# A change to a kernel

A Trainium2 kernel in raw Bass. Each change is traced through the code before it is run; then its result is given, and at the end why.

## The inputs

From the reference program:

~~~python
D_MODEL = 1024
BATCH = 1
SEQ = 256
DEPTH = 1
A_HEADS = 4
A_HEAD_DIM = 128
A_WIDTH = A_HEADS * A_HEAD_DIM
A_CHUNK = 128
B_WIDTH = 512
B_KERNEL = 31
C_HEADS = 8
C_NOPE = 64
C_ROPE = 32
C_QK_DIM = C_NOPE + C_ROPE
C_VDIM = 64
C_Q_RANK = 384
C_KV_RANK = 256
Q_BLOCK = 128
ROPE_THETA = 10000.0
N_BRANCHES = 3
N_EXPERTS = 16
EXPERT_FF = 1536
CAPACITY_FACTOR = 2
EPS = 1e-6
IN_SIZES = (
    A_WIDTH,
    A_WIDTH,
    A_WIDTH,
    A_WIDTH,
    4 * A_HEADS,
    2 * B_WIDTH,
    C_Q_RANK,
    C_KV_RANK,
    C_ROPE,
    N_BRANCHES * D_MODEL,
)
IN_WIDTH = int(sum(IN_SIZES))
IN_OFFSETS = tuple(int(o) for o in np.cumsum(IN_SIZES)[:-1])
DEPTH_2 = 2
N_A = DEPTH_2 // 2
N_B = DEPTH_2 - N_A
CHUNK = 128
D_GATE = D_MODEL
N_GROUPS = 8
GROUP_DIM = D_GATE // N_GROUPS
N_HEADS = 8
HEAD_DIM = 64
V_DIM = 2 * HEAD_DIM
QK_WIDTH = N_HEADS * 2 * HEAD_DIM
V_WIDTH = N_HEADS * V_DIM
D_FF = int(math.ceil(8 * D_MODEL / 3 / 256) * 256)
_drawn_inputs = setup_inputs
def setup_inputs(seed=0):
    out = dict(first_inputs(seed))
    for name, value in second_inputs(seed + 1).items():
        if name != "x":
            out[name + "_2"] = value
    return out
def setup_inputs(seed=0):
    import zlib
    import numpy as np
    out = dict(_drawn_inputs(seed))
    spreads = {}
    factors = {'a_norm_g': 25.452,
     'conv_ln_g': 19.686,
     'conv_ln_b': 19.896,
     'cq_norm_g': 8.0,
     'ckv_norm_g': 8.0,
     'q_norm_g': 8.0,
     'k_norm_g': 5.775,
     'a_v_norm_2': 66.96,
     'b_norm_2': 11.618,
     'b_lambda_2': 6.084,
     'b_subln_2': 95.764,
     'conv_b': 3.9,
     'ffn_norm_g': 8.0,
     'a_b_sp_2': 23.208,
     'ffn_norm_2': 3.753,
     'a_norm_2': 6.074,
     'kv_norm_2': 2.894}
    for name, (base, spread) in spreads.items():
        noise = np.random.default_rng([zlib.crc32(name.encode()), seed]).standard_normal(out[name].shape)
        drawn = base * np.exp(spread * noise) if base else spread * noise
        out[name] = __import__('jax').numpy.asarray(drawn.astype(out[name].dtype))
    for name, factor in factors.items():
        out[name] = (out[name] * factor).astype(out[name].dtype)
    return out
~~~

## The kernel

This version passes the check below. Parts that the changes do not touch are left out, as marked.

~~~python
import math
from contextlib import ExitStack
import concourse.bass as bass
from concourse import mybir
F32 = mybir.dt.float32
F32R = mybir.dt.float32r
ALU = mybir.AluOpType
ACT = mybir.ActivationFunctionType
AX = mybir.AxisListType
P = 128
SEQ = 256
T = SEQ // P
# ... lines 13 to 24 left out
N_EXP, E_FF = 16, 1536
# ... lines 26 to 63 left out
class Stream:
    def __init__(self, ctx, nc, name, ring, hi_bufs, lo_bufs, width=2048):
        self.width = width
        self.ring, self.slots, self.hi_bufs, self.lo_bufs = ring, ring.shape[1], hi_bufs, lo_bufs
        self.hi = self.lo = None
        self.landed = [ctx.enter_context(nc.semaphore(f"{name}_landed{i}")) for i in range(self.slots)]
# ... lines 70 to 72 left out
        self.used = ctx.enter_context(nc.semaphore(f"{name}_used"))
# ... lines 74 to 94 left out
    def load(self, sp, g):
        if g >= self.slots:
            sp.wait_ge(*self.lows[g - self.slots])
        for off, nk, n, src in self.pieces[g]:
            if self.pitch[g] is None:
                dst = self.ring[:, g % self.slots, off:off + nk * n].rearrange("p (k n) -> p k n", n=n)
            else:
                dst = self.ring[:, g % self.slots, 0:nk * self.pitch[g]].rearrange("p (k n) -> p k n", k=nk)[:, :, off:off + n]
            sp.dma_start(dst, src).then_inc(self.landed[g % self.slots], 16)
    def split_hi(self, act, g):
# ... lines 105 to 107 left out
        act.wait_ge(self.landed[g % self.slots], self.arrive[g])
        if g >= self.hi_bufs:
            act.wait_ge(self.used, g - self.hi_bufs + 1)
        act.activation(self.hi[:, g % self.hi_bufs, 0:n], self.ring[:, g % self.slots, 0:n],
                       ACT.Copy).then_inc(self.hi_ready, 1)
    def split_lo(self, eng, g):
# ... lines 114 to 117 left out
        if g >= self.lo_bufs and self.lo_bufs < self.hi_bufs:
            eng.wait_ge(self.used, g - self.lo_bufs + 1)
        eng.tensor_tensor(self.lo[:, g % self.lo_bufs, 0:n], self.ring[:, g % self.slots, 0:n],
# ... lines 121 to 130 left out
def dense_granule(pe, st, g, outs, hi, lo, k0, n, first, last, turned=None, part=None):
# ... lines 132 to 142 left out
    if end == nk:
        mm.then_inc(st.used, 1)
# ... lines 145 to 158 left out
def turn_tokens(pe, m, src, banks, some=range(DC // 2)):
# ... lines 160 to 182 left out
def row(m, name):
    a, n = ROWS[name]
    return m.rows[:, a:a + n]
# ... lines 186 to 188 left out
def mixer(nc, m, I):
    with ExitStack() as ctx:
        def sb(name, shape, dt=F32):
            return ctx.enter_context(nc.sbuf_tensor("sb_" + name, shape, dt))
        def sem(name):
            return ctx.enter_context(nc.semaphore(name))
        ring = m.mid[:, :].rearrange("p (s n) -> p s n", s=6)
        st = Stream(ctx, nc, "mix", ring[:, :, :], 5, 5, GRAN)
# ... lines 197 to 233 left out
        def early(*shape):
# ... lines 235 to 237 left out
            view = m.ring[:, used_up[0]:used_up[0] + n]
# ... lines 239 to 243 left out
        def late_room(*shape):
# ... lines 245 to 247 left out
            view = m.ring2[0:shape[0], used2[0]:used2[0] + n]
# ... lines 249 to 255 left out
        assert used2[0] == SLOT
# ... lines 257 to 305 left out
        x_in, const_in, rows_in, scale_ready = sem("x_in"), sem("const_in"), sem("rows_in"), sem("scale_ready")
        xhi_ready, xlo_ready = sem("xhi_ready"), sem("xlo_ready")
        dve_step, pool_step = sem("mix_dve_step"), sem("mix_pool_step")
        z_act, z_dve = sem("z_act"), sem("z_dve")
        gates_ready, fabs_ready, fexp_ready, logl_ready = (sem(s) for s in ("gates_ready", "fabs_ready", "fexp_ready", "logl_ready"))
        logf_ready, fcum_ps, ir_ready, irow_ps, irow_ready = (
            sem(s) for s in ("logf_ready", "fcum_ps", "ir_ready", "irow_ps", "irow_ready"))
        csum_ready, crstd_ready, cnorm_ready, cturn_ps, chi_ready, clo_ready = (
            sem(s) for s in ("csum_ready", "crstd_ready", "cnorm_ready", "cturn_ps", "chi_ready", "clo_ready"))
        pad_ready, sig_ready, u_ready, uturn_ps, upad_ready, conv_step = (
            sem(s) for s in ("pad_ready", "sig_ready", "u_ready", "uturn_ps", "upad_ready", "conv_step"))
        ctok_ps, bvar_ready, brstd_ready, bn_ready, bturn_ps, silu_ready, ybhi, yblo = (
            sem(s) for s in ("ctok_ps", "bvar_ready", "brstd_ready", "bn_ready", "bturn_ps", "silu_ready", "ybhi", "yblo"))
        qsq_ready, ksq_ready, hss_ready, hrs_ready, qrope_ready, krope_ready, kh_ready = (
            sem(s) for s in ("qsq_ready", "ksq_ready", "hss_ready", "hrs_ready", "qrope_ready", "krope_ready", "kh_ready"))
        qk_ps, qkT_ready, ib_ps, mneg_ready, decay_ready, emt_ready, score_ps, amat_ready, amT_ps, amT_ready, h_ps, hsum_ready, hrstd_ready, hn_ready, hturn_ps, yahi, yalo = (
            sem(s) for s in ("qk_ps", "qkT_ready", "ib_ps", "mneg_ready", "decay_ready", "emt_ready", "score_ps",
                             "amat_ready", "amT_ps", "amT_ready", "h_ps", "hsum_ready", "hrstd_ready", "hn_ready",
                             "hturn_ps", "yahi", "yalo"))
        cqk_ps, cT_ready, cs_ps, cmx_ready, cexp_ready, prT_ps, prT_ready, co_ps, otok_ready, cturned_ps, ychi, yclo = (
            sem(s) for s in ("cqk_ps", "cT_ready", "cs_ps", "cmx_ready", "cexp_ready", "prT_ps",
                             "prT_ready", "co_ps", "otok_ready", "cturned_ps", "ychi", "yclo"))
        merged_ready, mturn_ps, xnT_act, xnT_dve, x0_squared, x1_ready = (
            sem(s) for s in ("merged_ready", "mturn_ps", "xnT_act", "xnT_dve", "x0_squared", "x1_ready"))
        m.mixer_sems = range(st.landed[0].num, x1_ready.num + 1)
        slots = [(name, i) for name in order for i in range(len(blocks[name]))]
        slots.sort(key=lambda s: blocks[s[0]][s[1]][0])
        at_slot = {s: g for g, s in enumerate(slots)}
# ... lines 334 to 354 left out
        for w in range(C_HEADS // 2):
            for s, off in enumerate(spacing):
                put("v", 3, f"c{s + 1}", w, 6 * w + off)
            put("v", 3, "c2b", w, 6 * w + 1, second=True)
        for h in range(A_HEADS):
            for s, off in enumerate(spacing):
# ... lines 361 to 380 left out
        for g, (name, i) in enumerate(slots):
# ... lines 382 to 399 left out
        parity = {name: i % 2 for i, name in enumerate(order)}
# ... lines 401 to 430 left out
        def _(sp):
            sp.dma_start(m.x[:, :, :], I["x"][0].rearrange("(t p) d -> p t d", p=P)).then_inc(x_in, 16)
            for g in range(n_gran):
                st.load(sp, g)
                if g == LOOK - 1:
                    first = P + 8
                    sp.dma_start(m.consts[:, first:], I["c_consts"][:, first:]).then_inc(rows_in, 16)
                    sp.dma_start(m.rows[:, :], I["v_rows"]).then_inc(rows_in, 16)
                    sp.dma_start(sel[:, :, :], I["c_sel"]).then_inc(rows_in, 16)
                    sp.dma_start(m.wr[:, :, :], I["w_router"][0].rearrange("(k p) n -> p k n", p=P)).then_inc(m.wr_in, 16)
                if g in EARLY_AT:
                    if g == EARLY_AT[0]:
                        sp.wait_ge(yalo, A_HEADS)
                        sp.wait_ge(yclo, C_HEADS // 2)
                        sp.wait_ge(conv_step, 4 * B_TAPS)
                        sp.wait_ge(qrope_ready, 1)
                        sp.dma_start(m.rows[:, 0:CAP], I["c_late"][:, 3 * P:]).then_inc(m.late_in, 16)
                    load_expert(sp, m, I, 0, EARLY_AT.index(g))
            for i in range(RING, RING + 2):
                if i == RING:
                    sp.wait_ge(yblo, 4)
                elif i == RING + 1:
                    sp.wait_ge(merged_ready, 2)
                load_expert(sp, m, I, 0, i)
            load_down(sp, m, I, 0, 0)
            sp.wait_ge(*st.lows[max(g for g in range(n_gran) if g % st.slots < st.slots // 2)])
# ... lines 457 to 465 stand in the diff
            act.dma_start(m.consts[:, 0:first], I["c_consts"][:, 0:first]).then_inc(const_in, 16)
            act.dma_start(m.cols[:, :], I["v_cols"]).then_inc(const_in, 16)
            act.wait_ge(pad_ready, 1)
            act.activation(csm[:, 0, 0, 0:1], upad[:, 0, 0:1], ACT.Copy)
            act.wait_ge(const_in, 32)
            norm_hi_act(act, m, 0, NB4, xhi, col(m, "mix"), xhi_ready, 0, range(0, 2))
            st.split_hi(act, 0)
            norm_hi_act(act, m, 0, NB4, xhi, col(m, "mix"), xhi_ready, 0, range(2, 4))
            st.split_hi(act, 1)
            norm_hi_act(act, m, 0, NB4, xhi, col(m, "mix"), xhi_ready, 0, range(4, DC))
            for g in range(2, LOOK):
                st.split_hi(act, g)
            norm_act(act, m, 0)
            act.wait_ge(scale_ready, 1)
            act.wait_ge(m.sumsq_ready, T)
            for what, v in steps:
                if what == "split":
                    st.split_hi(act, v)
                elif what == "evac" and v not in by_dve:
                    b = zbanks(v)
                    n = blocks[v][0][3]
                    act.wait_ge(st.used, last_gran(v) + 1)
# ... lines 488 to 565 left out
                elif what == "m1b":
                    act.wait_ge(mneg_ready, v + 1)
                    for j, (a, n) in enumerate(parts):
# ... lines 569 to 609 left out
                elif what == "b5":
                    act.wait_ge(st.used, last_gran("gt5") + 1)
# ... lines 612 to 634 left out
        def _(pe):
# ... lines 636 to 638 left out
            for what, v in steps:
                if what == "gran":
# ... lines 641 to 659 left out
                    turned_at = {"u0": (xlo_ready, range(1, DC + 1)), "out0": (xlo_ready, range(DC + 1, 2 * DC + 1))}.get(name)
# ... lines 661 to 836 left out
        def _(dve):
# ... lines 838 to 865 left out
            for tab, name in enumerate(("q_g", "k_g")):
                g1, g2 = (row(m, name)[:, C_NOPE + a * 16:C_NOPE + (a + 1) * 16].unsqueeze(1).to_broadcast([P, T, 16]) for a in range(2))
                for i, (trig, g) in enumerate((("cos", g1), ("sin", g2), ("cos", g2), ("sin", g1))):
                    dve.tensor_tensor(turns[:, tab, i, :, :], const(m, trig).rearrange("p (t f) -> p t f", t=T), g, ALU.mult)
            link(dve.tensor_tensor(qk_gain[:, :], col(m, "q_nope"), col(m, "k_nope"), ALU.mult))
            for what, v in steps:
                if what == "split":
                    st.split_lo(dve, v)
                elif what == "evac" and v in ("u0", "u1"):
                    b, j = zbanks(v), int(v[1])
                    dve.wait_ge(st.used, last_gran(v) + 1)
# ... lines 877 to 887 left out
                elif what == "evac" and v in by_dve:
                    b = zbanks(v)
                    dve.wait_ge(st.used, last_gran(v) + 1)
# ... lines 891 to 998 left out
                elif what == "m1":
# ... lines 1000 to 1002 left out
                    for j, (a, n) in enumerate(parts):
# ... lines 1004 to 1012 left out
                elif what == "m2":
                    dve.wait_ge(score_ps, v + 1)
                    dve.wait_ge(emt_ready, v + 1)
                    for j, (a, n) in enumerate(parts):
# ... lines 1017 to 1121 left out
                    pool.tensor_tensor(hst[:, 2, :], hst[:, 1, :], m.half[:, 0:T], ALU.pow).then_inc(hrstd_ready, 1)
                elif what == "b2":
                    pool.wait_ge(bvar_ready, 1)
                    link(pool.tensor_scalar(bvar[:, :], bmv[:, :, 1], EPS, None, ALU.add))
                    pool.tensor_tensor(brstd[:, :], bvar[:, :], m.half[:, 0:T], ALU.pow).then_inc(brstd_ready, 1)
            pool.wait_ge(m.sumsq_ready, 2 * T)
            link(pool.tensor_tensor(m.sumsq[:, :], m.sumsq2[:, 0, :], m.sumsq2[:, 1, :], ALU.add))
            norm_pool(pool, m, 1)
J = P // CAP
FJ = E_FF // J
FB = FJ // P
GK = 2
SLOT = GK * E_FF
RING, RING2, MID = 4, 3, 2
NGU = 8
EARLY = NGU
NS = NGU + 2
PAIRS = (0, 2, 4, 6)
# ... lines 1140 to 1148 stand in the diff
        room = m.ring
    elif u < RING + RING2:
        room, u = m.ring2, u - RING
    elif u < RING + RING2 + MID:
        room, u = m.mid, u - RING - RING2
# ... lines 1154 to 1169 stand in the diff
        return expert_unit(m, NGU if last else HOME[NGU])[:, o * D:(o + 1) * D]
    return m.e_ring[:, (o - FB) * D:(o - FB + 1) * D]
def turn_hidden(dve, m):
    return dve.transpose(m.hT[:, :, :].rearrange("p b (j c) -> p (b j) c", c=CAP), m.sg[:, :].rearrange("c (p o) -> c o p", o=J * FB))
def load_down(sp, m, I, e, i):
    src = I["w_e_down"][0, e, :, :].rearrange("(p o) n -> p (o n)", p=P)
    if i == 0:
        sp.dma_start(expert_unit(m, HOME[NGU]), src[:, 0:SLOT]).then_inc(m.e_landed[NGU], 16)
    else:
        sp.dma_start(m.e_ring[:, 0:3 * SLOT], src[:, SLOT:]).then_inc(m.e_landed[NGU + 1], 16)
def load_last_rows(sp, m, I, e, i):
    src = I["w_e_down"][0, e, :, :].rearrange("(p o) n -> p (o n)", p=P)
    split = (FB - 1) * J * D
    if i == 0:
        sp.dma_start(expert_unit(m, NGU), src[:, 0:SLOT]).then_inc(m.e_landed[NGU], 16)
        sp.dma_start(m.e_ring[:, 0:split - SLOT], src[:, SLOT:split]).then_inc(m.e_landed[NGU], 16)
    else:
        sp.dma_start(m.e_ring[:, split - SLOT:3 * SLOT], src[:, split:]).then_inc(m.e_landed[NGU + 1], 16)
def experts(nc, m, I, st):
    with ExitStack() as ctx:
        def sb(name, shape, dt=F32):
            return ctx.enter_context(nc.sbuf_tensor("sb_" + name, shape, dt))
        def sem(name):
            return ctx.enter_context(nc.semaphore(name))
# ... lines 1194 to 1196 left out
        LAST = N_EXP - 1
        xn = sb("xn", [P, DC, T, P])
        late = m.rows[:, 0:CAP]
# ... lines 1200 to 1210 left out
        landed = m.e_landed
        smx_ready, exp_ready, aff_ready, affT_ps, rank_ready, rank_ps, hot0_ready, gather_ps, hot_ready, hotg_ready, xn_ready = (
            sem(s) for s in ("smx_ready", "exp_ready", "aff_ready", "affT_ps", "rank_ready", "rank_ps", "hot0_ready", "gather_ps",
                             "hot_ready", "hotg_ready", "xn_ready"))
        dve_step = sem("e_dve_step")
        used, xgs_ready, hotgs_ready, g_ps, gs_ready, sg_ready, h_ready, hT_ready, y0_ps, y_act, y_dve, scattered = (
            sem(s) for s in ("e_used", "xgs_ready", "hotgs_ready", "g_ps", "gs_ready", "sg_ready", "h_ready", "hT_ready",
                             "y0_ps", "y_act", "y_dve", "scattered"))
        gain = col(m, "ffn_pk")
        def by_rows(x):
            return x.rearrange("p (q k) -> p k q", k=DC)
        block = ctx.enter_context(nc.Block())
        @block.sync
        def _(sp):
            def load(e, i):
                sp.wait_ge(used, e * NS + (i + 1 - NS))
                if i < NGU:
                    load_expert(sp, m, I, e, i)
                else:
                    load_down(sp, m, I, e, i - NGU)
            def load_pairs(e, pairs):
                for i in pairs:
# ... lines 1233 to 1244 stand in the diff
            load_pairs(LAST, PAIRS[0:3])
            sp.wait_ge(used, LAST * NS + (NGU + 1 - NS))
            for i in range(NGU - 2, NGU):
                load_expert(sp, m, I, LAST, i, i)
            sp.wait_ge(used, LAST * NS)
            for i in range(2):
                load_last_rows(sp, m, I, LAST, i)
        @block.scalar
        def _(act):
            act.wait_ge(smx_ready, 1)
            for t in range(T):
                ins = act.activation(aff[:, t, :], ps[:, LOGIT, t * N_EXP:(t + 1) * N_EXP], ACT.Exp,
                                     bias=smx[:, 1, t:t + 1], scale=m.rstd[:, t:t + 1], accum_out=ssum[:, 0, t:t + 1])
            ins.then_inc(exp_ready, 1)
            for t in range(T):
                act.activation(xn[:, :, t, :], by_rows(m.x[:, t, :]), ACT.Copy, scale=m.rstd[:, t:t + 1]).then_inc(xn_ready, 1)
            def hidden(e):
                act.wait_ge(used, e * NS + 4)
                act.activation(sg[:, :], ps[:, GATE, 0:FJ], ACT.Silu).then_inc(sg_ready, 1)
# ... lines 1264 to 1268 left out
            hidden(0)
            out(0)
            with act.Fori(1, LAST) as e:
                hidden(e)
                out(e)
            hidden(LAST)
        @block.tensor
        def _(pe):
# ... lines 1277 to 1283 left out
            for t, h in ((1, 1), (0, 0), (0, 1)):
                start_sum(t, h)
            for h in range(WARM):
                pe.matmul(ps[:, GATE, :], m.ident, m.x[:, 0, 0:BANK], start=True, stop=True)
            pe.wait_ge(rank_ready, 1)
            for t in range(T):
                mm = pe.transpose(ps[:, RANK, t * N_EXP:(t + 1) * N_EXP], rank[:, t * P:(t + 1) * P], m.ident[0:N_EXP, 0:N_EXP])
            mm.then_inc(rank_ps, 1)
            def gather(e):
                pe.wait_ge(hot0_ready, e + 1)
                for c in range(DC):
                    for t in range(T):
                        mm = pe.matmul(ps[:, UP, SEQ + c * CAP:SEQ + (c + 1) * CAP], xn[:, c, t, :], hot0[:, t, :],
                                       start=t == 0, stop=t == T - 1)
                mm.then_inc(gather_ps, 1)
            pe.wait_ge(xn_ready, T)
            gather(0)
            def scatter(h):
                for t in range(T):
# ... lines 1303 to 1317 stand in the diff
                            mm = pe.matmul(ps[j * CAP:(j + 1) * CAP, GATE if i < 4 else UP, 0:FJ], xgs[:, k, :],
                                           rows[:, q * E_FF + j * FJ:q * E_FF + (j + 1) * FJ],
                                           start=i in (turn[0], RING) and q == 0, stop=i in (turn[-1], NGU - 1) and q == GK - 1)
                    mm.then_inc(used, 1)
            def out(e):
                pe.wait_ge(h_ready, e + 1)
                gather(e + 1)
                pe.wait_ge(hotgs_ready, e + 1)
                for t in range(T):
                    mm = pe.transpose(ps[:, UP, t * P:(t + 1) * P], hotgs[:, t, :, :].rearrange("p j c -> p (j c)"), m.ident)
                mm.then_inc(g_ps, 1)
                pe.wait_ge(hT_ready, e + 1)
                for i, rows in ((NGU, range(0, FB)), (NGU + 1, range(FB, J * FB))):
                    pe.wait_ge(landed[i], e * 16 + 16)
                    for h in range(2):
                        for o in rows:
                            b, j = o // J, o % J
                            mm = pe.matmul(ps[j * CAP:(j + 1) * CAP, DOWN[h], :], hT[:, b, j * CAP:(j + 1) * CAP],
                                           down_rows(m, o)[:, h * BANK:(h + 1) * BANK], start=b == 0, stop=b == FB - 1)
                        if i == NS - 1 and h == 0:
                            mm.then_inc(y0_ps, 1)
                    mm.then_inc(used, 1)
                pe.wait_ge(gs_ready, e + 1)
                pe.wait_ge(y_act, e + 1)
                scatter(0)
                pe.wait_ge(y_dve, e + 1)
# ... lines 1344 to 1350 stand in the diff
                out(e)
            hidden(LAST, pairs=PAIRS[0:3])
        @block.vector
        def _(dve):
            n_step = [0]
            def link(ins):
                n_step[0] += 1
                ins.then_inc(dve_step, 1)
                dve.wait_ge(dve_step, n_step[0])
            dve.wait_ge(m.rstd_ready, 2)
            link(dve.tensor_reduce(smx[:, 0, :], ps[:, LOGIT, 0:T * N_EXP].rearrange("p (t e) -> p t e", t=T), AX.X, ALU.max))
            dve.scalar_tensor_tensor(smx[:, 1, :], smx[:, 0, :], -1.0, m.rstd[:, :], ALU.mult, ALU.mult).then_inc(smx_ready, 1)
            dve.wait_ge(exp_ready, 1)
            link(dve.reciprocal(ssum[:, 1, :], ssum[:, 0, :]))
            for t in range(T):
                dve.tensor_scalar(aff[:, t, :], aff[:, t, :], ssum[:, 1, t:t + 1], None, ALU.mult).then_inc(aff_ready, 1)
            dve.wait_ge(affT_ps, 1)
            src = ps[0:N_EXP, AFF, 0:SEQ]
# ... lines 1369 to 1395 left out
            def hidden(e):
                dve.wait_ge(sg_ready, e + 1)
                dve.wait_ge(used, e * NS + NGU)
                dve.tensor_tensor(hs[:, :], ps[:, UP, 0:FJ], sg[:, :], ALU.mult).then_inc(h_ready, 1)
            def out(e):
# ... lines 1401 to 1404 left out
                dve.wait_ge(used, e * NS + NS)
                dve.tensor_copy(ysb[:, BANK:], ps[:, DOWN[1], :]).then_inc(y_dve, 1)
            hidden(0)
            out(0)
            with dve.Fori(1, LAST) as e:
                hidden(e)
                out(e)
            hidden(LAST)
        @block.gpsimd
        def _(pool):
# ... lines 1415 to 1424 left out
            with pool.Fori(0, N_EXP - 1) as e:
# ... lines 1426 to 1429 left out
def second_stream(m, ctx, nc, I):
    st = Stream(ctx, nc, "net", m.ring[:, :].rearrange("p (s n) -> p s n", n=2048), 3, 3)
# ... lines 1432 to 1462 left out
def add_to_x(dve, m, st, at, name, banks, h, done=None):
    dve.wait_ge(st.used, at[name][-1] + 1)
# ... lines 1465 to 1469 left out
def gmlp(nc, m, I, st, at, use):
    with ExitStack() as ctx:
        def sb(name, shape, dt=F32):
            return ctx.enter_context(nc.sbuf_tensor("sb_" + name, shape, dt))
        def sem(name):
            return ctx.enter_context(nc.semaphore(name))
        ps = m.ps
        def room(u, n=0):
            return expert_unit(m, u)[:, n:n + 2 * D]
        ut, vt = (room(u).rearrange("p (t d) -> p t d", t=T) for u in (NGU + 1, NGU + 2))
        wsp = room(NGU - 1)[:, 0:D].rearrange("p (q s) -> p q s", q=G_GROUPS)
        gain = room(NGU - 1)[:, D:]
        bst, bmv, bvar, brs = sb("g_bst", [P, T, 2, 6]), sb("g_bmv", [P, T, 2]), sb("g_bvar", [P, T]), sb("g_brs", [P, T])
        tmp = room(NGU + 3).rearrange("p (q t d) -> p q t d", q=G_GROUPS, t=T)
        wsp_in, gain_in, wsp_ready = sem("wsp_in"), sem("gain_in"), sem("wsp_ready")
        z_act, var_ready, rs_ready, v_ready, sp_ps, mix_ready, mixT_ps, mhi, mlo, out_read = (
            sem(s) for s in ("g_z_act", "g_var_ready", "g_rs_ready", "g_v_ready", "sp_ps", "g_mix_ready", "g_mixT_ps",
                             "g_mhi", "g_mlo", "g_out_read"))
        dve_step, tmp_ready = sem("g_dve_step"), sem("g_tmp_ready")
        xhi_ready, xlo_ready = sem("g_xhi_ready"), sem("g_xlo_ready")
        hT_ready, g_ps, gs_ready, y_ps, y_act, y_dve, sum_ps, x_act, x_dve = (
            sem(s) for s in ("g_hT_ready", "g_g_ps", "g_gs_ready", "g_y_ps", "g_y_act", "g_y_dve", "g_sum_ps",
                             "g_x_act", "g_x_dve"))
        GATE, UP, DOWN = 4, 5, (6, 7)
        LAST = N_EXP - 1
# ... lines 1495 to 1503 left out
        def _(sp):
            for g in range(st.slots):
                st.load(sp, g)
            sp.dma_start(wsp[:, :, :], I["w_spT"]).then_inc(wsp_in, 16)
            sp.dma_start(gain[:, :], I["a_v_norm_2"][0].partition_broadcast(P)).then_inc(gain_in, 16)
            for g in range(first + st.slots, last + 1 + st.slots):
                st.load(sp, g)
        @block.scalar
        def _(act):
# ... lines 1513 to 1535 left out
            for i, name in enumerate(order):
# ... lines 1537 to 1543 left out
                act.wait_ge(st.used, at[name][-1] + 1)
# ... lines 1545 to 1547 left out
            for i, g in enumerate(at["go0"] + at["go1"]):
# ... lines 1549 to 1566 left out
        def _(pe):
# ... lines 1568 to 1571 left out
            for i, (rows, idle) in enumerate((((0, 1), 6), ((2,), 1))):
                for _ in range(idle):
                    pe.matmul(ps[:, GATE, :], m.ident, m.x[:, 0, 0:BANK], start=True, stop=True)
                pe.wait_ge(m.e_landed[NGU + i], LAST * 16 + (32, 16)[i])
                for h in range(2):
                    for b in rows:
# ... lines 1578 to 1605 left out
            def turn(half):
# ... lines 1607 to 1614 left out
            for i, name in enumerate(order):
# ... lines 1616 to 1619 left out
                for j, g in enumerate(at[name]):
# ... lines 1621 to 1624 left out
                    for part in ((0, 2), (2, 4)):
                        if name == "u1" and j == 1 and part[0]:
                            turn(0)
                        dense_granule(pe, st, g, [ps[:, b, :] for b in zb(i)], m.xhi, m.xlo, 4 * j, BANK, j == 0, j == 1,
                                      None, part)
            for h in range(2):
                for j, g in enumerate(at[f"go{h}"]):
# ... lines 1632 to 1634 left out
                    for part in ((0, 3), (3, 4)):
                        if h == 0 and j == 0 and part[0]:
                            turn(1)
# ... lines 1638 to 1698 left out
def swiglu(nc, m, I, st, at, l, use, base, finish, out=None):
    with ExitStack() as ctx:
        def sb(name, shape, dt=F32):
            return ctx.enter_context(nc.sbuf_tensor(f"sb_f{l}_" + name, shape, dt))
        def sem(name):
            return ctx.enter_context(nc.semaphore(f"f{l}_" + name))
# ... lines 1705 to 1708 left out
        xhi_ready, xlo_ready, silu_ready, ft_ready, turn_ps, ahi_ready, alo_ready, sums_ready, x_ready = (
            sem(s) for s in ("xhi_ready", "xlo_ready", "silu_ready", "ft_ready", "turn_ps", "ahi_ready", "alo_ready",
                             "sums_ready", "x_ready"))
        final = out is not None
        if final:
            gain_row, gain_in = sb("gain_row", [P, D]), sem("gain_in")
            y, halves, ends = sb("y", [P, T, D]), sb("halves", [P, T, 2]), sb("ends", [P, T, 2])
            half_sum, scaled, first_done, mean_done, end_ready, y_act, y_dve = (
                sem(s) for s in ("half_sum", "scaled", "first_done", "mean_done", "end_ready", "y_act", "y_dve"))
# ... lines 1718 to 1732 left out
        def w_hi(act, i, it):
            g = g0 + i
            n = st.size(g)
            act.wait_ge(st.landed[g % st.slots], shift(it, 16 * len(st.pieces[g])) + st.arrive[g])
            act.wait_ge(st.used, shift(it, ROUND) + (g - st.hi_bufs + 1))
            act.activation(st.hi[:, g % st.hi_bufs, 0:n], st.ring[:, g % st.slots, 0:n], ACT.Copy).then_inc(st.hi_ready, 1)
# ... lines 1739 to 1742 left out
        def w_lo(eng, i, it):
# ... lines 1744 to 1746 left out
            eng.tensor_tensor(st.lo[:, g % st.hi_bufs, 0:n], st.ring[:, g % st.slots, 0:n],
# ... lines 1748 to 1757 left out
        def _(sp):
            def load(i, it):
                g = g0 + i
                lo_done(sp, i - st.slots, it)
                for off, nk, n, src in pieces(i, it):
                    dst = st.ring[:, g % st.slots, off:off + nk * n].rearrange("p (k n) -> p k n", n=n)
                    sp.dma_start(dst, src).then_inc(st.landed[g % st.slots], 16)
            def pieces(i, it):
# ... lines 1766 to 1770 left out
                rows = I["ffn_w_gu_2"][l, k * P:(k + 4) * P, :]
                return [(a * 4 * FW, 4, FW, rows[:, bass.ds(it * (BLOCKS * FW) + (a * D_FF + b * FW), FW)]
                         .rearrange("(k p) n -> p k n", p=P)) for a in range(2)]
            for i in range(st.slots, 3 + ROUND):
                st.load(sp, g0 + i)
            with sp.Fori(0, TURNS - 1) as it:
                for r in range(ROUND):
                    load(3 + ROUND + r, it)
            for i in range(3 + ROUND * TURNS, n_gran):
                st.load(sp, g0 + i)
            for g in range(g0 + n_gran, min(g0 + n_gran + st.slots, len(st.pieces))):
                st.load(sp, g)
# ... lines 1783 to 1789 left out
        def _(act):
# ... lines 1791 to 1796 left out
            def part(b, it):
                i = gu_index(b)
                for r in range(0 if b else 1, 3 if b else 2):
# ... lines 1800 to 1803 left out
                    if r == 1:
                        act.wait_ge(st.used, shift(it, ROUND) + (g0 + i + 2))
# ... lines 1806 to 1813 left out
            with act.Fori(0, TURNS) as it:
# ... lines 1815 to 1831 left out
        def _(pool):
            norm_pool(pool, m, use)
            with pool.Fori(0, TURNS) as it:
# ... lines 1835 to 1850 left out
        def _(pe):
            def gate_up(b, it, js=(0, 1)):
                for j in js:
# ... lines 1854 to 1866 left out
                    mm.then_inc(st.used, 1)
# ... lines 1868 to 1870 left out
            def one_sum(b, t, h):
# ... lines 1872 to 1876 left out
                for k in range(FC):
                    at_, al_ = hi[:, k, t * P:(t + 1) * P], lo[:, k, t * P:(t + 1) * P]
                    for n, (a, w) in enumerate(((at_, whi), (at_, wlo), (al_, whi))):
                        mm = pe.matmul(out, a, w[:, k, hs], start=b == 0 and k == 0 and n == 0, stop=True, skip_group_check=True)
                return mm
            def down(b, it):
                weights_ready(b, it)
                for t in range(T):
                    if b == FN - 2 and t == 1:
                        turn(FN - 1, 0)
# ... lines 1887 to 1890 left out
                mm.then_inc(st.used, 1)
            def last_downs():
# ... lines 1893 to 1895 left out
                turn(FN - 1, 0)
# ... lines 1897 to 1900 left out
                one_sum(FN - 2, 1, 1).then_inc(st.used, 1)
# ... lines 1902 to 1904 left out
                one_sum(FN - 1, 1, 1).then_inc(st.used, 1)
            def turn(b, it):
# ... lines 1907 to 1913 left out
            turn(0, 0)
            gate_up(1, 0, (1,))
            down(0, 0)
            turn(1, 0)
            with pe.Fori(0, TURNS) as it:
                for b in range(2, 2 + BLOCKS):
                    gate_up(b, it)
                    down(b - 1, it)
                    turn(b, it)
# ... lines 1923 to 1929 left out
        def _(dve):
# ... lines 1931 to 1955 left out
            with dve.Fori(0, TURNS) as it:
# ... lines 1957 to 1966 left out
            for t in range(T) if final else ():
                for h in range(2):
                    if 2 * t + h < 3:
                        dve.wait_ge(sums_ready, 2 * t + h + 1)
                    else:
                        dve.wait_ge(st.used, g0 + n_gran)
# ... lines 1973 to 1988 left out
def diff_attention(nc, m, I, st, at, use, base, finish):
    with ExitStack() as ctx:
        def sb(name, shape, dt=F32):
            return ctx.enter_context(nc.sbuf_tensor("sb_" + name, shape, dt))
        def sem(name):
            return ctx.enter_context(nc.semaphore(name))
# ... lines 1995 to 1998 left out
        def mid(*shape):
            n = math.prod(shape)
            view = m.mid[:, used_up[0]:used_up[0] + n]
# ... lines 2002 to 2004 left out
        qt, kt, vt = mid(T, D), mid(T, D), sb("d_v", [P, T, D])
        dist, lam_in_ = sb("dist", [P, 3 * P]), mid(N_LAM)
        lam, lamw = sb("lam", [P, 8]), mid(2 * D_DIM)
        sub = sb("sub", [P, 1])
        qkT, bias = mid(2, SEQ), mid(2, 3 * P)
# ... lines 2010 to 2013 left out
        ost, on = sb("d_ost", [P, 3, T]), mid(T, D_V)
        xhi_ready, xlo_ready, z_act, dist_in, lam_in, dve_step, pool_step = (
            sem(s) for s in ("d_xhi_ready", "d_xlo_ready", "d_z_act", "d_dist_in", "d_lam_in", "d_dve_step", "d_pool_step"))
        lsum_ready, lexp_ready, lam_ready = sem("lsum_ready"), sem("lexp_ready"), sem("lam_ready")
        bias_ready, qk_ps, qkT_ready, s_ps, mx_ready, e_ready, a_ready, aT_ps, aT_ready, o_ps, osum_ready, ors_ready, on_ready, oT_ps, ohi, olo = (
            sem(s) for s in ("bias_ready", "d_qk_ps", "d_qkT_ready", "s_ps", "d_mx_ready", "e_ready", "a_ready", "aT_ps",
# ... lines 2020 to 2041 left out
        def _(sp):
            sp.dma_start(dist[:, :], I["c_late"][:, 0:3 * P]).then_inc(dist_in, 16)
            sp.dma_start(lam_in_[:, :], I["v_lam"]).then_inc(lam_in, 16)
            for g in range(first + st.slots, last + 1 + st.slots):
                st.load(sp, g)
        @block.scalar
        def _(act):
            def evac(name):
                act.wait_ge(st.used, at[name][-1] + 1)
# ... lines 2051 to 2127 left out
        def _(pe):
            def granule(name, j, part=None):
# ... lines 2130 to 2135 left out
                hi, lo = {"q": (m.xhi, m.xlo), "o": (yhi, ylo)}.get(name[0], (khi, klo))
                turned = {"q0": (m.lo_ready, [base + n for n in (1, 2, 3, 4, 5, 6, 9, 10)]),
                          "k0": (m.lo_ready, [base + n for n in (13, 14, 15, 16, 7, 8, 11, 12)])}.get(name)
# ... lines 2139 to 2241 left out
                    link(dve.scalar_tensor_tensor(ratio[:, :], sm[:, s % 2, 0:2], lam[:, 5:6], sm[:, s % 2, 6:8], ALU.mult, ALU.mult))
                    for t in range(T):
                        ins = dve.scalar_tensor_tensor(e[:, 0, spans[t]], e[:, 1, spans[t]], ratio[:, t:t + 1], e[:, 0, spans[t]],
                                                       ALU.mult, ALU.add)
                    ins.then_inc(a_ready, 1)
                if s >= 1:
                    dve.wait_ge(ohi, s)
                    dve.scalar_tensor_tensor(ylo[:, s - 1, :], ps[:, AO, SEQ:], sub[:, 0:1], yhi[:, s - 1, :].bitcast(F32),
                                             ALU.mult, ALU.subtract).then_inc(olo, 1)
                for g in splits[s] if s >= 1 else splits[0][1:]:
                    st.split_lo(dve, first + g)
            add_to_x(dve, m, st, at, "o0", zb("o0"), 0, m.x_half)
            norm_lo_dve(dve, m, use + 1, [0, 1, 2, 3], m.xhi, m.xlo, col(m, "ffn1"), m.hi_ready, m.lo_ready, base + 2 * DC, range(4))
def program(nc, I, out):
    m = Shared()
    with ExitStack() as ctx:
        def sb(name, shape, dt=F32):
            return ctx.enter_context(nc.sbuf_tensor("sb_" + name, shape, dt))
# ... lines 2260 to 2265 stand in the diff
        m.ident, m.half = const(m, "ident"), const(m, "half")
        m.sumsq_ready, m.meansq_ready, m.rstd_ready = sem("sumsq_ready"), sem("meansq_ready"), sem("rstd_ready")
        m.wr, m.wr_in, m.logits_ps = sb("wr", [P, DC, N_EXP]), sem("wr_in"), sem("logits_ps")
        m.sumsq2, m.warm = sb("sumsq2", [P, 2, T]), sb("warm", [P, 1])
        m.xturn_ps, m.out_done = sem("xturn_ps"), sem("out_done")
        m.x_half, m.hi_ready, m.lo_ready = sem("x_half"), sem("hi_ready"), sem("lo_ready")
# ... lines 2272 to 2277 stand in the diff
            def room(name, *shape):
                return late.enter_context(nc.sbuf_tensor("sb_" + name, [P, *shape], F32, side="right"))
            with ExitStack() as first:
                m.ring2 = first.enter_context(nc.sbuf_tensor("sb_ring2", [P, RING2 * SLOT], F32))
                with ExitStack() as under:
                    def below(name, shape, side):
                        return under.enter_context(nc.sbuf_tensor("mix_" + name, [P, *shape], F32R, side=side))
                    m.mix_whi, m.mix_yahi = below("whi", [5, GRAN], "left"), below("yahi", [4, SEQ], "left")
                    m.mix_wlo = below("wlo", [5, GRAN], "right")
                    m.mix_xhi, m.mix_xlo = below("xhi", [DC, SEQ], "right"), below("xlo", [DC, SEQ], "right")
                m.spare = first.enter_context(nc.sbuf_tensor("sb_spare", [P, SPARES * SLOT], F32))
                m.e_ring = room("e_ring", (SPARE - RING - RING2 - MID) * SLOT)
                mixer(nc, m, I)
                m.hotgs, m.sg, m.hT = room("hotgs", T, P // CAP, CAP), room("sg", FJ), room("hT", FB, P)
                a = CONSTS["anti"][0]
                m.gs, m.ysb = m.consts[:, a:a + SEQ], m.xs[:, 1, :]
                experts(nc, m, I, st)
            m.xhi, m.xlo = sb("xhi2", [P, DC, SEQ], F32R), sb("xlo2", [P, DC, SEQ], F32R)
# ... lines 2296 to 2299 left out
        def after_ffn(dve):
            dve.wait_ge(st.used, at["ffn0"] + 3 * FN)
# ... lines 2302 to 2309 left out
_INS = ["x", "w_in", "w_a_out", "w_b_out", "w_uq", "w_ukv", "w_c_out", "w_out", "w_router", "w_e_gate", "w_e_up",
        "w_e_down", "a_w_in_2", "a_v_norm_2", "a_w_out_2", "ffn_w_gu_2", "ffn_w_down_2", "kv_w_2",
        "b_w_q_2", "b_w_o_2", "final_norm_2"]
def constants():
# ... lines 2314 to 2319 left out
    turn = lambda y: y.reshape(T, P, 16).transpose(1, 0, 2).reshape(P, T * 16)
    c = {
# ... lines 2322 to 2324 left out
        "cos": turn(np.cos(ang)), "sin": turn(np.sin(ang)),
# ... lines 2326 to 2332 left out
def arrays_of(inputs):
    import numpy as np
    f = {k: np.asarray(v) for k, v in inputs.items()}
    one = np.ones(P, np.float32)
    vec = {"mix": f["mix_norm_g"], "a_norm": f["a_norm_g"], "conv_w": f["conv_w"], "conv_b": f["conv_b"],
           "ln_g": f["conv_ln_g"], "ln_b": f["conv_ln_b"], "cq": f["cq_norm_g"], "ckv": f["ckv_norm_g"],
           "ffn": f["ffn_norm_g"], "ffn_pk": f["ffn_norm_g"].reshape(P, DC).T, "gmlp": f["a_norm_2"], "ffn0": f["ffn_norm_2"][0], "ffn1": f["ffn_norm_2"][1],
           "kv": f["kv_norm_2"], "bq": f["b_norm_2"], "b_sp": f["a_b_sp_2"], "subln": f["b_subln_2"]}
    for name in ("q", "k"):
        vec[f"{name}_nope"] = np.concatenate([one[:C_ROPE], f[f"{name}_norm_g"].reshape(-1)[:C_NOPE], one[C_QK:]])
    rows = {"b_if": f["b_if"], "q_g": f["q_norm_g"], "k_g": f["k_norm_g"]}
    arrays = {n: np.ascontiguousarray(f[n]) for n in _INS}
    arrays["w_spT"] = np.ascontiguousarray(f["a_w_sp_2"][0].transpose(2, 0, 1))
    arrays["v_cols"] = np.ascontiguousarray(np.concatenate([vec[n].reshape(-1, P).T for n in COLS], 1))
    line = np.concatenate([rows[n].reshape(-1) for n in ROWS])
    arrays["v_rows"] = np.ascontiguousarray(np.broadcast_to(line, (P, N_ROWS)))
    arrays["v_lam"] = np.ascontiguousarray(np.broadcast_to(f["b_lambda_2"].reshape(-1), (P, N_LAM)))
    arrays["c_consts"], arrays["c_sel"], arrays["c_late"] = constants()
    return arrays
def kernel(**inputs):
# ... lines 2353 to 2359 stand in the diff
    program(nc, I, out)
    return run_bass_kernel_spmd(nc, [arrays], core_ids=[0]).results[0]["out"]
~~~

## The check

Each version is built for the chip and then run in the instruction-level simulator with its race detector on. The run must end, and the outputs must be finite and agree with the reference within bounds. A version can fail by a data race, a semaphore race, a deadlock, NaN or inf, wrong values, a read of memory that it has not written, or a refusal by the build. The simulator fills memory that was never written with NaN and refuses most reads of bytes that still belong to an earlier tile. The race detector takes semaphore waits and drains, with what follows from them, as order. Queue order serves between TensorE's matmuls and transposes, except in the row-tile case below; on another engine it does not order a compute instruction's write after an earlier compute instruction's read, whatever the distance. It also counts as data races, when nothing orders them, two engines on one PSUM bank and 32-partition quadrant, reads included; two matmuls from different row tiles of one tiling mode into one bank and quadrant; and two Pool instructions in which different Q7 cores both read or both write the same 16 partitions, the cores being counted from each operand's start partition. A wait on an engine's compute instruction covers its earlier compute instructions. Most reads of SBUF or PSUM bytes last written under another tensor's name are refused, padding included.

## Change 1, to the kernel above

~~~diff
--- before.py
+++ after.py
@@ -457,9 +457,11 @@
             load_expert(sp, m, I, 0, RING + 2)
             sp.wait_ge(*st.lows[max(g for g in range(n_gran) if g % st.slots >= st.slots // 2)])
             load_expert(sp, m, I, 0, RING + 3)
+            load_second(sp, m, I, 2)
             sp.wait_ge(st.used, n_gran)
             load_down(sp, m, I, 0, 1)
-            load_pair(sp, m, I, 1, 0, True)
+            for i in range(2):
+                load_second(sp, m, I, i)
         @block.scalar
         def _(act):
             first = P + 8
@@ -1140,9 +1142,14 @@
 TURN0 = (2, 3, 0, 1)
 HOME = {NGU - 2: NGU - 1, NGU - 1: NGU, NGU: NGU - 2}
 SPARE, SPARES = NGU + P // CAP, 2
+EXTRA = SPARE + SPARES
+ROOMS1 = {0: SPARE, 1: SPARE + 1, 2: EXTRA, 3: 2, 4: 3, 5: 4, 6: 5, 7: 7}
+FREED1 = {3: 1, 4: 2, 5: 5, 6: 6, 7: 7}
 LOGIT, AFF, RANK = 0, 6, 7
 WARM = 3
 def expert_unit(m, u):
+    if u == EXTRA:
+        return m.extra[:, :]
     if u >= SPARE:
         return m.spare[:, (u - SPARE) * SLOT:(u - SPARE + 1) * SLOT]
     if u < RING:
@@ -1154,16 +1161,21 @@
     else:
         room, u = m.e_ring, u - RING - RING2 - MID
     return room[:, u * SLOT:(u + 1) * SLOT]
+def load_second(sp, m, I, i):
+    w = I["w_e_gate"] if i < 4 else I["w_e_up"]
+    r = (i % 4) * SLOT
+    src = w[0, 1, :, :].rearrange("(p k) n -> p (k n)", p=P)[:, r:r + SLOT]
+    sp.dma_start(expert_unit(m, ROOMS1[i]), src).then_inc(m.second_landed[i], 16)
 def load_expert(sp, m, I, e, i, unit=None):
     w = I["w_e_gate"] if i < 4 else I["w_e_up"]
     r = (i % 4) * SLOT
     src = w[0, e, :, :].rearrange("(p k) n -> p (k n)", p=P)[:, r:r + SLOT]
     sp.dma_start(expert_unit(m, HOME.get(i, i) if unit is None else unit), src).then_inc(m.e_landed[i], 16)
-def load_pair(sp, m, I, e, i, spare=False):
+def load_pair(sp, m, I, e, i):
     w = I["w_e_gate"] if i < 4 else I["w_e_up"]
     r = (i % 4) * SLOT
     src = w[0, e, :, :].rearrange("(p k) n -> p (k n)", p=P)[:, r:r + 2 * SLOT]
-    room, u = (m.spare, 0) if spare else (m.ring, i) if i < RING else (m.ring2, i - RING) if i < NGU - 2 else (m.mid, 0)
+    room, u = (m.ring, i) if i < RING else (m.ring2, i - RING) if i < NGU - 2 else (m.mid, 0)
     sp.dma_start(room[:, u * SLOT:(u + 2) * SLOT], src).then_inc(m.e_landed[i], 16)
 def down_rows(m, o, last=False):
     if o < FB:
@@ -1233,12 +1245,18 @@
                     sp.wait_ge(used, e * NS + (i + 2 - NS))
                     load_pair(sp, m, I, e, i)
             sp.sem_clear(m.mixer_sems)
-            for n, i in enumerate(TURN0[0:2]):
-                sp.wait_ge(used, n + 1)
-                load_expert(sp, m, I, 1, i)
-            for i in range(RING, NS):
+            for i in range(3, NGU):
+                sp.wait_ge(used, FREED1[i])
+                load_second(sp, m, I, i)
+            for i in range(NGU, NS):
                 load(1, i)
-            with sp.Fori(2, LAST) as e:
+            for i in PAIRS:
+                last_in_rooms = {0: 1, 2: 4, 4: 6, 6: 7}[i]
+                sp.wait_ge(used, NS + last_in_rooms + 1)
+                load_pair(sp, m, I, 2, i)
+            for i in range(NGU, NS):
+                load(2, i)
+            with sp.Fori(3, LAST) as e:
                 load_pairs(e, PAIRS)
                 for i in range(NGU, NS):
                     load(e, i)
@@ -1303,15 +1321,17 @@
                     mm = pe.matmul(ps[:, ACC[2 * t + h], :], gs[:, t * P:(t + 1) * P], ysb[:, h * BANK:(h + 1) * BANK],
                                    start=False, stop=True, skip_group_check=True)
                 mm.then_inc(scattered, 1)
-            def hidden(e, pairs=(), spare=(), turn=range(RING)):
+            def hidden(e, pairs=(), rooms={}, turn=range(RING)):
                 pe.wait_ge(xgs_ready, e + 1)
                 for i in (*turn, *range(RING, NGU)):
                     alone = len(pairs) == 3 and i >= NGU - 2
-                    rows = expert_unit(m, SPARE + i if i in spare else i if alone else HOME.get(i, i))
-                    if alone and i == NGU - 1:
-                        pe.wait_ge(landed[i], 3 * 16)
+                    rows = expert_unit(m, rooms.get(i, i if alone else HOME.get(i, i)))
+                    if rooms:
+                        pe.wait_ge(m.second_landed[i], 16)
+                    elif alone and i == NGU - 1:
+                        pe.wait_ge(landed[i], 2 * 16)
                     elif i - 1 not in pairs:
-                        pe.wait_ge(landed[i], e * 16 + 16)
+                        pe.wait_ge(landed[i], e * 16 if pairs else 16)
                     for q in range(GK):
                         k = (i % 4) * GK + q
                         for j in range(J):
@@ -1344,7 +1364,7 @@
                 scatter(1)
             hidden(0, turn=TURN0)
             out(0)
-            hidden(1, (0,), (0, 1))
+            hidden(1, rooms=ROOMS1)
             out(1)
             with pe.Fori(2, LAST) as e:
                 hidden(e, pairs=PAIRS)
@@ -2260,6 +2280,7 @@
         def sem(name):
             return ctx.enter_context(nc.semaphore(name))
         m.ps = ctx.enter_context(nc.psum_tensor("ps", [P, 8, BANK], F32))
+        m.extra = sb("extra", [P, SLOT])
         m.x, m.xs = sb("x", [P, T, D]), sb("xs", [P, T, D])
         m.sumsq, m.meansq, m.rstd = sb("sumsq", [P, T]), sb("meansq", [P, T]), sb("rstd", [P, T])
         m.consts, m.cols, m.rows = sb("consts", [P, N_CONSTS]), sb("cols", [P, N_COLS]), sb("rows", [P, N_ROWS])
@@ -2272,6 +2293,7 @@
         m.ring = sb("ring", [P, RING * SLOT])
         m.late_in = sem("late_in")
         m.e_landed = [sem(f"e_landed{i}") for i in range(NS)]
+        m.second_landed = [sem(f"second_landed{i}") for i in range(NGU)]
         m.mid = sb("mid", [P, MID * SLOT])
         st, at = second_stream(m, ctx, nc, I)
         with ExitStack() as late:
@@ -2353,7 +2375,7 @@
     import numpy as np
     import concourse.bacc as bacc
     from concourse.bass_utils import run_bass_kernel_spmd
-    nc = bacc.Bacc("TRN2", target_bir_lowering=False, num_devices=1)
+    nc = bacc.Bacc("TRN2", target_bir_lowering=False, num_devices=1, dynamic_dma_scratch_size=1024)
     arrays = arrays_of(inputs)
     I = {n: nc.dram_tensor(n, a.shape, mybir.dt.from_np(a.dtype), kind="ExternalInput").ap() for n, a in arrays.items()}
     out = nc.dram_tensor("out", (1, SEQ, D), F32, kind="ExternalOutput").ap()
~~~

### Trace

1. The diff, hunk by hunk.
- Mixer sync: adds `load_second(sp, m, I, 2)` into `m.extra`; the pair load into `m.spare` becomes `load_second` 0 and 1.
- Constants: `EXTRA` = 14, `ROOMS1`, `FREED1`; `expert_unit` maps 14 to `m.extra`.
- `load_second` increments `m.second_landed[i]`; `load_pair` loses `spare`.
- Experts sync: expert 1 by `FREED1`, expert 2 peeled, `Fori(3, LAST)`.
- PE `hidden`: `rooms`, new thresholds on `landed`; `hidden(1, rooms=ROOMS1)`.
- `program`: `m.extra` [128, SLOT], eight new semaphores.
- `kernel`: `dynamic_dma_scratch_size=1024`.

2. Constants. `SPARE = NGU + P // CAP`, and `load_down` fills `3 * SLOT` of `e_ring`, whose size is `(SPARE - 9) * SLOT`. So SPARE = 12, J = 4, CAP = 32, SLOT = 3072 fp32 = 12 KiB per partition, NS = 10.
Units: 0-3 `ring`, 4-6 `ring2`, 7-8 `mid`, 9-11 `e_ring`, 12-13 `spare`, 14 `extra`. HOME = {6: 7, 7: 8, 8: 6}.

3. Expert 0 on PE. TURN0 = (2, 3, 0, 1), then 4..7, one `used` increment each:
- used 1: i=2, unit 2. used 2: i=3, unit 3. used 3: unit 0. used 4: unit 1.
- used 5: unit 4. used 6: unit 5. used 7: i=6, unit 7. used 8: i=7, unit 8.
- used 9: down rows in unit 6. used 10: `e_ring`.

4. Can expert 1's loads overwrite a unit expert 0 still reads?
- i=3 into unit 2 waits used ≥ 1: free.
- i=4 into unit 3 waits 2: free.
- i=5 into unit 4 waits 5: free.
- i=6 into unit 5 waits 6: free.
- i=7 into unit 7 waits 7: free.
- `load(1, 8)` waits 10 + 9 − 10 = 9 for unit 6; `load(1, 9)` waits 10 for `e_ring`.
Each threshold equals the count of the last reader. The increments sit on the matmuls themselves, and the Trainium skill, "TensorE: Matmul & The Clock Gate", states that matmuls complete in program order.

5. Mixer-side loads. `load_second(2)` writes `m.extra`, a new tensor that has no earlier user among the printed lines; it is allocated at program level, outside the `under` stack. Its first read is in `hidden(1)` behind `second_landed[2] ≥ 16`, under the same name. Loads 0 and 1 write `spare` slots 0 and 1, which overlay the `mix_` tensors freed with `under`. Both come after `sp.wait_ge(st.used, n_gran)`, and together they cover exactly `[0 : 2*SLOT]`, the range of the removed pair load. No wait went with that load. Each `second_landed[i]` gets one DMA and one wait at 16, so no other increment can meet the wait.

6. Are the new semaphores cleared by `sp.sem_clear(m.mixer_sems)`? That range runs from the mixer's `st.landed[0].num` to `x1_ready.num`. `second_landed` is allocated in `program` beside `e_landed`, before `mixer` runs, so it lies outside the range. Eight more semaphores count against the 256 on the core, of which some are reserved. The full count depends on left-out lines; the printed names at the mixer come to roughly 130.

7. Expert 1 on PE, default turn 0..7:
- used 11: unit 12. used 12: unit 13. used 13: extra.
- used 14: unit 2 (i=3). used 15: unit 3 (i=4). used 16: unit 4 (i=5).
- used 17: unit 5 (i=6). used 18: unit 7 (i=7). used 19: unit 6. used 20: `e_ring`.
Sources use `r = (i % 4) * SLOT` of gate or up for expert 1, matching `k = (i % 4) * GK + q`. `start` is set at i = 0 and 4, `stop` at 3 and 7, so both accumulation groups open correctly.

8. Expert 2's pairs, waiting `NS + last_in_rooms + 1`:
- Pair 0 writes units 0, 1 and waits 12. Their last reader was expert 0 at used 4.
- Pair 2 writes units 2, 3 and waits 15. Their last readers are at 14 and 15.
- Pair 4 writes `ring2` slots 0, 1 (units 4, 5) and waits 17. Last readers 16, 17.
- Pair 6 writes `mid` slots 0, 1 (units 7, 8) and waits 18. Unit 7 is read at 18, unit 8 at 8.
- `load(2, 8)` waits 19 and `load(2, 9)` waits 20.
The thresholds rise along the sync queue (1, 2, 5, 6, 7, 9, 10, 12, 15, 17, 18, 19, 20), and each load is issued before the PE step that needs it: i=3 is needed for used 14, pair 0 for 21. No cycle forms.

9. Counts on `landed`. Expert 0 gives 16 to each of 0..7, and PE waits 16 (`pairs` empty, e = 0). Expert 1 no longer increments 0..7. Even i: expert 2 raises to 32 = 2·16; expert 7 to 16 + 6·16 = 112 = 7·16; expert 14 to 224. These match `e * 16`. Odd i is skipped by `i - 1 not in pairs` and covered by the pair's wait.
Inside `pe.Fori`, `pairs` is a Python tuple, so `e * 16 if pairs else 16` picks the register expression at build time.
`landed[8]` and `landed[9]` still receive one load per expert before the last, matching `e * 16 + 16` in `out`; for the last, `load_last_rows` adds 32 and 16, matching the gmlp wait of `LAST * 16 + (32, 16)`.

10. Can a later DMA fill an early wait? For e = 3, pair i waits used ≥ 30 + i + 2 − 10 = 22 + i, which is expert 2's read of i+1, after PE's wait on `landed[i]`. Expert 2's pair loads wait at 12 or more, after all expert-0 waits. Each wait has one possible source.

11. Last expert, e = 15, pairs (0, 2, 4).
- `landed[0, 2, 4]` reach 16 + 13·16 + 16 = 240 = 15·16.
- i=6 is alone and 5 is not in pairs, so it waits 240. `landed[6]` = 16 + 13·16 + 16 from `load_expert(LAST, 6, 6)` = 240.
- i=7 waits 2·16. `landed[7]` gets expert 0 and LAST only, 32. The old 48 included expert 1's single load, now moved to `second_landed`.
All three agree. Unit 6 and unit 7 are guarded by the wait at 149, expert 14's down read.

12. Later users. gmlp's `room` uses units 7, 9, 10, 11, and the second stream uses `ring`. Expert 1's accesses end at used 20, before PE's later increments. `u == EXTRA` is tested before `u >= SPARE`, so 14 never indexes past `spare`.

13. Space. `m.extra` adds 12,288 bytes per partition for the whole program. The Trainium skill, "SBUF — State Buffer", gives a 16 KiB descriptor scratch for software-generated DMAs. If 1024 is bytes, 15,360 are freed, a net gain of 3,072. The total cannot be formed, since many shapes are left out. Every printed `dma_start` is on sync or scalar; the gpsimd blocks are mostly left out. On what the builder does with this argument, the Trainium skill does not say.

14. Weighing. Every write-after-read threshold matches its last reader, every `landed` count agrees at the first, middle and last expert, and the waits form no cycle. The open risk is a build refusal over space or the scratch argument, which the printed lines neither show nor exclude. The riskiest new access is pair 2 of expert 2 overwriting unit 3, which expert 1 reads at i=4; `sp.wait_ge(used, NS + last_in_rooms + 1)` at 15 closes it. The forecast is a pass.

Verdict before the run: it passes the check (chance of passing: 85 in 100).

### Result

The version passed the check. It also gave the right result on a Trainium2 chip.

## Why change 1 passed

A near version failed with a semaphore race:

~~~text
SemaphoreRace: PE (I-3310) waits for semaphore $115 e_landed4 >= 16, which can be met by SP (I-237) (incremented it to 16) and also by SP (I-3126) (incremented it to 32): on hardware the wait may pass after either.
~~~

From that version to this one (the hunks that bear on the fault; 3 others are left out):

~~~diff
--- before.py
+++ after.py
@@ -1161,4 +1162,9 @@
         room, u = m.e_ring, u - RING - RING2 - MID
     return room[:, u * SLOT:(u + 1) * SLOT]
+def load_second(sp, m, I, i):
+    w = I["w_e_gate"] if i < 4 else I["w_e_up"]
+    r = (i % 4) * SLOT
+    src = w[0, 1, :, :].rearrange("(p k) n -> p (k n)", p=P)[:, r:r + SLOT]
+    sp.dma_start(expert_unit(m, ROOMS1[i]), src).then_inc(m.second_landed[i], 16)
 def load_expert(sp, m, I, e, i, unit=None):
     w = I["w_e_gate"] if i < 4 else I["w_e_up"]
@@ -1242,5 +1248,5 @@
             for i in range(3, NGU):
                 sp.wait_ge(used, FREED1[i])
-                load_expert(sp, m, I, 1, i, ROOMS1[i])
+                load_second(sp, m, I, i)
             for i in range(NGU, NS):
                 load(1, i)
@@ -1321,8 +1327,10 @@
                     alone = len(pairs) == 3 and i >= NGU - 2
                     rows = expert_unit(m, rooms.get(i, i if alone else HOME.get(i, i)))
-                    if alone and i == NGU - 1:
-                        pe.wait_ge(landed[i], 3 * 16)
+                    if rooms:
+                        pe.wait_ge(m.second_landed[i], 16)
+                    elif alone and i == NGU - 1:
+                        pe.wait_ge(landed[i], 2 * 16)
                     elif i - 1 not in pairs:
-                        pe.wait_ge(landed[i], e * 16 + 16)
+                        pe.wait_ge(landed[i], e * 16 if pairs else 16)
                     for q in range(GK):
                         k = (i % 4) * GK + q
@@ -2286,4 +2294,5 @@
         m.late_in = sem("late_in")
         m.e_landed = [sem(f"e_landed{i}") for i in range(NS)]
+        m.second_landed = [sem(f"second_landed{i}") for i in range(NGU)]
         m.mid = sb("mid", [P, MID * SLOT])
         st, at = second_stream(m, ctx, nc, I)
~~~

The easiest place to break is the early issue of expert 1's loads. `FREED1 = {3: 1, 4: 2, 5: 5, 6: 6, 7: 7}` guards the room being overwritten, not the semaphore being raised. Load i=4 goes into unit 3 once `used` reaches 2, while PE reaches expert 0's wait on `landed[4]` only after raising `used` to 4.

In the near version that load was `load_expert(sp, m, I, 1, i, ROOMS1[i])`, which increments `m.e_landed[4]`. Two unordered DMAs then fed one wait, as the message says: `e_landed4 >= 16` can be met by I-237 (16) and by I-3126 (32). These are likely expert 0's and expert 1's loads; the message names no source lines.

The rule comes from the message and from the Trainium skill, "DMA: Bandwidth & Descriptors": with two DMAs in flight on one semaphore, the later one's increments can fill the count before the earlier has landed. In the passing kernel `load(1, i)` waited for `used` at i + 1, 5 for i=4, which follows that wait.

Here `then_inc(m.second_landed[i], 16)` and `pe.wait_ge(m.second_landed[i], 16)` give each wait one source. After expert 1, the thresholds on `landed[0]` to `landed[7]` drop by one load: `e * 16 if pairs else 16` and `2 * 16`. This version was also right on a chip; no chip run of the near version is given.

The trace in hindsight. Steps 5, 9, 10 and 11 decided it: one DMA per `second_landed[i]`, and `landed` recounted at 32, 112, 224, 240.

Step 14 is false in "Every write-after-read threshold matches its last reader": by step 8, pair 0 of expert 2 waits 12, while its rooms were last read at used 4. That wait is only later than the room needs, so the access is safe and the forecast stands.

The trace did not note that `FREED1[4]` = 2 precedes expert 0's `landed[4]` wait, the hazard the new semaphores remove.

Steps 6 and 13 rested on left-out lines, and step 5 on unprinted `SPARES`-room users in the mixer. The pass settles space, semaphore count and `dynamic_dma_scratch_size=1024`.

To carry over. When a prefetch DMA is issued earlier or into a different room, check two things separately: that the room's last reader is done, and that, for every earlier wait on the DMA's completion semaphore, the DMA's increment is ordered after that wait or after the increments that the wait counts. If the semaphore changes, recount every later threshold on the old one.
